# A change to a kernel

A Trainium2 kernel in raw Bass. Each change is traced through the code before it is run; then its result is given, and at the end why.

## The inputs

From the reference program:

~~~python
D_MODEL = 1024
BATCH = 1
SEQ = 256
DEPTH = 1
CHUNK = 64
N_META = 16
SB_BLOCK = 128
HEAD_DIM = 64
SB_HEADS = D_MODEL // 128
RW_HEADS = D_MODEL // 128
C_SB = SB_HEADS * HEAD_DIM
C_RW = RW_HEADS * HEAD_DIM
W_LORA = 64
A_LORA = 64
V_LORA = 32
G_LORA = 160
RW_COLS = 3 * C_RW + W_LORA + A_LORA + G_LORA
IN_COLS = 3 * C_SB + RW_COLS + 2 * D_MODEL
FFN_HIDDEN = ((8 * D_MODEL // 3 + 255) // 256) * 256
RMS_EPS = 1e-6
GN_EPS = 64e-5
GDN_HEADS = 4
GDN_DK = 128
GDN_DV = 128
HG_HEADS = 4
HG_DK = 128
HG_DV = 128
GDN_QK = GDN_HEADS * GDN_DK
GDN_V = GDN_HEADS * GDN_DV
HG_K = HG_HEADS * HG_DK
HG_V = HG_HEADS * HG_DV
D_MIX = GDN_V + HG_V
D_IN = 2 * GDN_QK + 2 * GDN_V + 2 * GDN_HEADS + 2 * HG_K + 2 * HG_V
CONV_K = 4
N_EXPERTS = 64
N_GROUPS = 8
TOPK_GROUPS = 4
TOP_K = 8
D_EXPERT = 256
D_SHARED = 256
ROUTE_SCALE = 2.5
MOE_BLOCK = 128
EPS = 1e-6
_drawn_inputs = setup_inputs
def setup_inputs(seed=0):
    out = dict(first_inputs(seed))
    for name, value in second_inputs(seed + 1).items():
        if name != "x":
            out[name + "_2"] = value
    return out
def setup_inputs(seed=0):
    import zlib
    import numpy as np
    out = dict(_drawn_inputs(seed))
    spreads = {}
    factors = {'ln_x_b': 2.996,
     'norm1_w_2': 4.291,
     'gdn_norm_w_2': 24.953,
     'hg_lb_2': 6.467,
     'hg_norm_w_2': 20.785,
     'final_norm_w_2': 8.74,
     'w_up': 2.712,
     'a0': 3.073,
     'norm2_w_2': 8.0,
     'router_bias_2': 6.68}
    for name, (base, spread) in spreads.items():
        noise = np.random.default_rng([zlib.crc32(name.encode()), seed]).standard_normal(out[name].shape)
        drawn = base * np.exp(spread * noise) if base else spread * noise
        out[name] = __import__('jax').numpy.asarray(drawn.astype(out[name].dtype))
    for name, factor in factors.items():
        out[name] = (out[name] * factor).astype(out[name].dtype)
    return out
~~~

## The kernel

This version passes the check below. Parts that the changes do not touch are left out, as marked.

~~~python
import numpy as np
import concourse.bass as bass
from concourse import mybir
from contextlib import ExitStack, nullcontext
F32 = mybir.dt.float32
F32R = mybir.dt.float32r
ALU = mybir.AluOpType
ACT = mybir.ActivationFunctionType
AX = mybir.AxisListType
P = 128
D = 1024
KD = D // P
N_META, SEQ = 16, 256
# ... lines 14 to 23 left out
T2 = SEQ
GH = 4
# ... lines 26 to 36 left out
    def __init__(self, nc, ctx, name, after=None):
        self.name = name
        self.sem = ctx.enter_context(nc.semaphore(name)) if after is None else after.sem
        self.first = self.value = 0 if after is None else after.value
    def count(self, n):
        return self.first + n
    def on(self, instruction, by=1):
        instruction.then_inc(self.sem, by)
        self.value += by
        return self.value
class Memory:
    def __init__(self, tensor, at, end):
        self.tensor, self.at, self.end = tensor, at, end
    def take(self, *shape):
        n = int(np.prod(shape))
        view = self.view(self.at, *shape)
        self.at += n
        assert self.at <= self.end, (self.at, self.end)
        return view
# ... lines 56 to 77 left out
def build(nc, a, out):
    ctx = ExitStack()
    with ctx:
# ... lines 81 to 89 left out
        def place_at(name, shape, at, dt=F32R):
            assert at % 8 == 0 and at + int(np.prod(shape[1:])) <= total
            return nc.alloc_sbuf_tensor_at(name, shape, dt, offset=BASE + 4 * at)
        bank = [ctx.enter_context(nc.psum_tensor(f"bank{i}", [P, 512], F32)) for i in range(8)]
# ... lines 94 to 96 left out
        ones = mem.take(P)
# ... lines 98 to 109 left out
        eps_rms, eps_gn, one_col = mem.take(1), mem.take(1), mem.take(1)
# ... lines 111 to 115 left out
        mod = mem.take(6 * KD)
# ... lines 117 to 119 left out
        def param(name, i=0):
            if name in ROWS0:
                r = ROWS0[name][0] + i
                return vec0[:, r:r + 1]
            r = ROWS1[name][0] + i
            return vec1[:, r:r + 1]
        pe_s = Signal(nc, ctx, "tensor_done")
        act_s = Signal(nc, ctx, "scalar_done")
        dve_s = Signal(nc, ctx, "vector_done")
# ... lines 129 to 133 left out
        V, S, G, T = nc.vector, nc.scalar, nc.gpsimd, nc.tensor
        def columns(w, a0, a1):
            return [(w[:, a0:a1].rearrange("(k p) c -> p k c", p=P), 0, a1 - a0)]
        plan = []
        w_in, w_in2 = a["w_in"][0], a["w_in_2"][0]
        edges = [0, 512, 1024, 1536, 2048, 2560, 3072, 3360]
        for c0, c1 in zip(edges, edges[1:]):
            plan.append((KD, c1 - c0, columns(w_in, c0, c1)))
        gate_slot = {}
        for i, c0 in enumerate((3360, 3872, 4384, 4896)):
# ... lines 144 to 148 left out
        RW_OUT = len(plan)
# ... lines 150 to 159 left out
        for n in range(0, FT, 4):
            rows = min(4, FT - n)
# ... lines 162 to 168 stand in the diff
            plan.append((KD, 512, columns(a["w_out_2"][0], 512 * n, 512 * n + 512)))
        ready_at, counts = [], [0] * RING
        for n, (_, _, parts) in enumerate(plan):
            counts[n % RING] += 16 * len(parts)
            ready_at.append(counts[n % RING])
        slot_freed = {}
        issued = [0]
        def slot(n):
            rows, width, _ = plan[n]
            return ring[:, n % RING, 0:rows * width].rearrange("p (k c) -> p k c", k=rows)
        def load_slots(sp, upto):
# ... lines 180 to 187 left out
        def await_slot(pe, n):
            pe.wait_ge(slot_ready[n % RING].sem, ready_at[n])
        CUT = 3
# ... lines 191 to 196 left out
        def project(sources, n, tiles, evacuate, first_slot, n_slots, parts, owner=lambda m: ("act", "dve")[m % 2], banks=8,
# ... lines 198 to 214 left out
            def operands(part):
# ... lines 216 to 219 left out
                s, c0, w, _ = tiles[i]
                rows = plan[s][0]
                return slot(s)[:, :, c0:c0 + w], w_hi[i % CUT][:, 0:rows, 0:w], w_lo[i % CUT][:, 0:rows, 0:w]
            with nc.Block() if block is None else nullcontext(block) as block:
                @block.sync
                def _(sp):
                    load_slots(sp, first_slot + n_slots + RING)
                    if "sp" in between:
                        between["sp"](sp)
                @block.scalar
                def _(act):
                    def cut(part):
                        if part[0] == "w":
                            await_slot(act, tiles[part[1]][0])
# ... lines 234 to 271 left out
                    def _(pool):
                        between["pool"](pool)
# ... lines 274 to 348 left out
        def put_in(engine, m, psum):
# ... lines 350 to 354 left out
            dst = (kT[:, m - 4, 0:T1] if m < 8 else vT[:, m - 8, :] if m < 12
# ... lines 356 to 538 left out
        two = lambda b: b[:, :].rearrange("p (a b) -> p a b", b=T2)
        MODC, ROUND = 512, 32
# ... lines 541 to 551 left out
        def ada_load(sp, slots, n):
            i = (n % ROUND) % len(slots)
            if n % ROUND >= len(slots):
                sp.wait_ge(s_ada.sem, n - len(slots) + 1)
            cb, k = n // KD, n % KD
            ada_ready[i].on(sp.dma_start(slots[i], a["w_ada_2"][0][k * P:k * P + P, cb * MODC:cb * MODC + MODC]), 16)
# ... lines 558 to 564 left out
        def ada_copy(act, slots, r, rows):
            act.wait_ge(s_ada.sem, ROUND * (r + 1))
            s_ada_row.on(S.activation(slots[0], rows[:, :], ACT.Copy))
# ... lines 568 to 585 left out
        IN_ATTENTION, IN_FRONT = 3, 16
        for i in range(4):
            slot_freed[gate_slot[i]] = s_side, SIDE.index(("gate", 4 * i + 3)) + 1
        slot_freed[SB_OUT] = s_side, SIDE.index(("part", KD - 1)) + 1
# ... lines 590 to 595 left out
        def side_tile(pe, t):
            kind, m = SIDE[t]
            n, col, x = (gate_slot[m // 4], m % 4, xnT) if kind == "gate" else (SB_OUT, m, y_sb)
            await_slot(pe, n)
            if IN_ATTENTION <= t < IN_FRONT:
                before = [i for i in range(IN_ATTENTION, t) if side_at[i] == side_at[t]]
                if before:
                    pe.wait_ge(s_sidec.sem, copied(before[-1]))
# ... lines 604 to 617 left out
            def _(pool):
                pool_s.on(G.memset(v_tok[:, 2, :], 0.0))
            @block.tensor
            def _(pe):
                for i, n in enumerate(NT_TOK):
                    for j in range(CT):
                        t = T.transpose(bank[i][0:n, j * P:j * P + P], vT[:, j, i * P:i * P + n], ident)
                    pe_s.on(t)
            @block.vector
            def _(dve):
                dve.wait_ge(pool_s.sem, pool_s.value)
                for i, n in enumerate(NT_TOK):
                    dve.wait_ge(pe_s.sem, pe_s.value - 2 + i)
                    dve_s.on(V.tensor_copy(v_tok[0:n, i, :], bank[i][0:n, :]))
# ... lines 632 to 644 left out
            def _(sp):
                for n in range(ROUND):
                    ada_load(sp, ada_w, n)
# ... lines 648 to 759 left out
            def _(sp):
                load_slots(sp, gate_slot[3] + 1)
            @block.gpsimd
            def _(pool):
                for ap in (vS[:, :, 0:CH], vS[:, :, CH + T1:CH + T1P], Q2[:, :, NCH - 1, :, :], K2[:, :, NCH - 1, :, :]):
                    pool.wait_ge(pool_s.sem, pool_s.on(G.memset(ap, 0.0)))
# ... lines 766 to 780 left out
            def _(act):
                for t in range(IN_ATTENTION, IN_ATTENTION + 5):
                    side_copy(act, t)
                act.wait_ge(dve_s.sem, dve_s.value)
                act_s.on(S.activation(sh[0:64, 8, :], sh[0:64, 8, :], ACT.Tanh))
                n = act_s.on(S.activation(g_in, g_in, ACT.Sigmoid))
# ... lines 787 to 849 left out
            def _(act):
                act.wait_ge(dve_s.sem, dve_s.value)
                act.wait_ge(act_s.sem, act_s.on(S.activation(grow, grow, ACT.Ln)))
                act_s.on(S.activation(grow, grow, ACT.Exp, scale=-0.5))
# ... lines 854 to 872 left out
            def _(act):
                for t in range(IN_ATTENTION + 8, IN_FRONT):
                    side_copy(act, t)
# ... lines 876 to 894 left out
        with nc.Block() as block:
            dve0, pe0, act0 = dve_s.value, pe_s.value, act_s.value
            @block.tensor
            def _(pe):
# ... lines 899 to 908 left out
                for ch in range(NCH):
                    if ch >= 2:
                        pe.wait_ge(act_s.sem, act0 + 2 * (ch - 1))
# ... lines 912 to 935 left out
        with nc.Block() as block:
            dve0, pe0, act0 = dve_s.value, pe_s.value, act_s.value
            @block.gpsimd
            def _(pool):
                for n in range(6):
                    for half in HALF:
                        pool.wait_ge(pool_s.sem, pool_s.on(G.tensor_copy(low2[half, n, :], lower[n][half, half])))
# ... lines 943 to 951 left out
            def _(act):
                for g in range(NCH):
                    act.wait_ge(pe_s.sem, pe0 + g + 1)
                    act_s.on(S.activation(L[:, group(g), :], four(bank[g]), ACT.Copy))
            @block.vector
            def _(dve):
                dve.wait_ge(pool_s.sem, pool_s.value)
                for g in range(NCH):
                    dve.wait_ge(act_s.sem, act0 + g + 1)
# ... lines 961 to 972 left out
            def _(act):
                for g in range(NCH):
                    act.wait_ge(pe_s.sem, pe0 + NCH + g + 1)
                    act_s.on(S.activation(Xs[:, group(g), :], four(bank[g]), ACT.Copy))
# ... lines 977 to 1008 left out
                def products(b, left, right):
                    for q in range(CT):
                        for half in HALF:
                            mm = T.matmul(b[half, q * CH:q * CH + CH], left(half, q), right(half, q), start=True, stop=True)
                    return mm
# ... lines 1014 to 1193 left out
        AT_HID = AT_FMEM + 12 * T2
# ... lines 1195 to 1199 left out
        parts = (x_hi, x_lo, [place_at(f"merge_w_hi{i}", [P, KD, P], AT_HID + i * D) for i in range(CUT)],
                 [place_at(f"merge_w_lo{i}", [P, KD, P], AT_HID + (CUT + i) * D) for i in range(CUT)])
# ... lines 1202 to 1228 left out
        def cut_piece(act, r):
            n, src = piece(r)
            await_slot(act, n)
# ... lines 1232 to 1292 left out
        with nc.Block() as block:
# ... lines 1294 to 1352 left out
            def _(act):
                act.wait_ge(s_normed.sem, s_normed.value)
            merged0 = dve_s.value
            project([y_rw[:, :, N_META:T1], None], T2,
                    [(RW_OUT, m * P, P, 0) for m in range(KD)] + [(W_OUT + m // 4, (m % 4) * P, P, 1) for m in range(KD)],
                    merge, RW_OUT, 3, parts, owner=lambda m: "dve", rows_from=KD, block=block,
# ... lines 1359 to 1367 left out
        LOW = KD * T2 + 12 * (3 + T2) + 5 * GH * T2
# ... lines 1369 to 1371 left out
        xT = hT[:, :, N_META:T1]
        low = Memory(second_kept, 0, LOW)
        ht = low.take(KD, T2)
        raw2 = low.take(12, 3 + T2)
        proj_b = low.take(5, GH, T2)
        gate_a, f_b, i_b, q_b, gate_b = (proj_b[:, i] for i in range(5))
        o_all = view(LOW, KD, T2)
# ... lines 1379 to 1407 left out
        s_x2lo = Signal(nc, ctx, "second_x_lo_ready", after=s_ryc)
        s_bahi = Signal(nc, ctx, "beta_gate_weights_split", after=s_st)
        s_strsq = Signal(nc, ctx, "stream_out_squares", after=s_state)
        s_stracc = Signal(nc, ctx, "stream_out_squares_added", after=s_lm)
        s_strn = Signal(nc, ctx, "stream_out_norm", after=s_w)
# ... lines 1413 to 1415 left out
        block = ffn_stack.enter_context(nc.Block())
        @block.sync
        def _(sp):
            load_slots(sp, W_IN2 + RING)
# ... lines 1420 to 1509 left out
        def _(pool):
# ... lines 1511 to 1518 left out
            for j in range(1, KD):
                pool.wait_ge(s_strsq.sem, s_strsq.count(j + 1))
# ... lines 1521 to 1523 left out
        def second_gains_dve(dve):
            c0 = ROWS0["norm1_w_2"][0]
# ... lines 1526 to 1548 left out
        def second_norm_act(act):
# ... lines 1550 to 1558 left out
            s_root2.on(S.activation(rs_in, bank[0][:, 0:T2], ACT.Sqrt, bias=eps_in, scale=1.0 / D))
            for m in range(KD):
# ... lines 1561 to 1567 stand in the diff
        MIX2 = (total - AT_MIX2) // 8 * 8
        m2 = Memory(place_at("mixer2_memory", [P, MIX2], AT_MIX2, F32), 0, MIX2)
        qkv = m2.take(12, T2)
        gcB = m2.take(GH, T2)
        beB = m2.take(GH, T2)
# ... lines 1573 to 1575 left out
        ealog = m2.take(1)
        row_t = m2.take(T2)
# ... lines 1578 to 1584 stand in the diff
        s_silu2 = Signal(nc, ctx, "conv_silu")
        s_sqr = Signal(nc, ctx, "qk_squares")
        s_ssq = Signal(nc, ctx, "qk_square_sums")
        s_qln = Signal(nc, ctx, "qk_log_sums")
# ... lines 1589 to 1594 left out
        s_wide = Signal(nc, ctx, "rows_spread")
        s_widec = Signal(nc, ctx, "rows_spread_copied")
        s_cols = Signal(nc, ctx, "rows_turned")
# ... lines 1598 to 1605 stand in the diff
                for i in range(2):
# ... lines 1607 to 1610 left out
                s_ba.on(mm)
# ... lines 1612 to 1626 stand in the diff
                pe.wait_ge(s_qln.sem, 4)
                for i, rows in enumerate((rows_g, rows_b)):
                    for h in range(GH):
# ... lines 1630 to 1636 stand in the diff
                        t = T.transpose(bank[6][:, (2 * i + c) * GH:(2 * i + c) * GH + GH], rows[0:GH, c * P:c * P + P], ident[0:GH, 0:GH])
                s_cols.on(t)
        def front_act(act, m):
# ... lines 1640 to 1655 stand in the diff
                s_row_act.on(S.activation(rows_g[0:GH, :], rows_g[0:GH, :], ACT.Exp, scale=-1.0))
                act.wait_ge(s_row_act.sem, 3)
                s_row_act.on(S.activation(rows_g[0:GH, :], rows_g[0:GH, :], ACT.Ln, bias=one_col[0:GH, :]))
# ... lines 1659 to 1669 stand in the diff
                s_bound.on(S.activation(e_hg, e_hg, ACT.Exp))
                act.wait_ge(s_qln.sem, 4)
# ... lines 1672 to 1683 stand in the diff
                        if j == 3:
                            s_conv.on(V.tensor_scalar(qkv[:, c, :], raw2[:, c, 3:3 + T2], w, None, ALU.mult))
                        else:
# ... lines 1687 to 1713 stand in the diff
                s_bound.on(V.reciprocal(lb1, lb1))
                dve.wait_ge(s_bound.sem, s_bound.count(6))
# ... lines 1716 to 1727 stand in the diff
                dve.wait_ge(s_row_dve.sem, 1)
                s_row_dve.on(V.tensor_tensor(rows_g[0:GH, :], rows_g[0:GH, :], t, ALU.add))
                dve.wait_ge(s_row_dve.sem, 2)
# ... lines 1731 to 1752 stand in the diff
# ... lines 1753 to 1762 left out
        Xc, Tc, Lc, LMc = (small_of(LM2, 256 * i, B32) for i in range(4))
        WWc, W5, W6 = small_of(WW2, 0, B32), small_of(WW2, 256, B32), small_of(WW2, 512, 64)
# ... lines 1765 to 1774 left out
        with nc.Block() as block:
# ... lines 1776 to 1782 stand in the diff
# ... lines 1783 to 1792 left out
# ... lines 1793 to 1800 stand in the diff
                    for c in range(2):
                        dve_s.on(V.tensor_scalar(Dm[:, 2 * h + c, :], gcB[:, h, c * P:c * P + P], cols[:, c, h:h + 1], 0.0,
# ... lines 1803 to 1819 left out
            def _(dve):
                dve.wait_ge(act_s.sem, act0 + 1)
# ... lines 1822 to 1840 left out
            def _(pe):
                pe.wait_ge(dve_s.sem, marks["n2"])
                for q in range(2):
# ... lines 1844 to 1849 stand in the diff
# ... lines 1850 to 1855 left out
                dve.wait_ge(dve_s.sem, dve_s.on(V.tensor_tensor(Tc, Lc, wide(near_lower[:, 0, :], ALL, 2 * GH), ALU.mult)))
# ... lines 1857 to 1862 stand in the diff
                    act_s.on(S.activation(L2[:, 4 * q:4 * q + 4, :], pair(bank[q]), ACT.Copy))
            @block.gpsimd
            def _(pool):
                pool_s.on(G.memset(Tm2[0:64, :, 0:64], 0.0))
                pool.wait_ge(dve_s.sem, marks["cut"])
                pool.wait_ge(pe_s.sem, marks["turned"] + 1)
                pool_s.on(G.memset(X2, 0.0))
        s_lm2 = Signal(nc, ctx, "delta_level_blocks")
# ... lines 1871 to 1885 stand in the diff
                    n, g = todo2[i]
                    if i >= 2:
                        dve.wait_ge(s_w2.sem, i - 1)
                    s_lm2.on(V.tensor_tensor(LMc[:, part_of(g), :], Lc[:, part_of(g), :], wide(near_lower[:, n, :], ALL, 4), ALU.mult))
# ... lines 1890 to 1903 stand in the diff
                    s_grown.on(V.tensor_copy(Tm2[b, :, b], Tc[b]))
# ... lines 1905 to 1907 left out
            def _(pe):
                def products(to, left, right, g):
                    for q in range(4):
                        for b in B:
                            mm = T.matmul(to[b, q * B32:q * B32 + B32], left[b, 4 * g + q, :], right[b, 4 * g + q, :], start=True, stop=True)
                    return mm
                def block_product(i):
# ... lines 1915 to 1958 stand in the diff
                        act.wait_ge(s_xw2.sem, i - 1)
                    s_wc2.on(S.activation(WWc[:, part_of(g), :], compact(bank[g]), ACT.Copy))
# ... lines 1961 to 1964 left out
                for lo, hi in ((B[0], B[1]), (B[2], B[3])):
                    s_far2c.on(S.activation(X2[lo, :, hi], strip(bank[0], B32)[lo], ACT.Copy, scale=-1.0))
                act.wait_ge(s_far2.sem, s_far2.count(3))
# ... lines 1968 to 1973 stand in the diff
# ... lines 1974 to 1981 left out
        with nc.Block() as block:
            @block.sync
            def _(sp):
                for n in range(ROUND + 22, ROUND + 30):
                    ada_load(sp, ada_w2, n)
# ... lines 1987 to 2006 left out
            def _(pe):
                turn(pe, 0)
            @block.tensor
            def _(pe):
                pe.wait_ge(dve_s.sem, marks["rhs"])
                for h in range(GH):
                    mm = T.matmul(bank[0][:, h * P:h * P + P], X2[:, 2 * h, :], RR[:, h, :], start=True, stop=True)
                pe_s.on(mm)
# ... lines 2015 to 2032 left out
            def _(act):
                act.wait_ge(pe_s.sem, pe_s.value - 1)
                act_s.on(S.activation(S2, pair(bank[1]), ACT.Copy))
                s_gate_a.on(S.activation(q_sig, mats(q_b), ACT.Sigmoid))
                turned(act, 0)
# ... lines 2038 to 2046 left out
            def _(dve):
                dve.wait_ge(s_gate_a.sem, s_gate_a.count(2))
                for h in range(GH):
                    s_gate_d.on(V.tensor_scalar(f_b[:, h, :], f_b[:, h, :], lb1[:, h:h + 1], lb[:, h:h + 1], ALU.mult, ALU.add))
            @block.vector
            def _(dve):
                dve.wait_ge(pe_s.sem, pe_s.value)
                vt = vtok.rearrange("p (h c) t -> p h c t", c=2)
                dve.wait_ge(dve_s.sem, dve_s.on(V.tensor_tensor(RR, vt[:, :, 1, :], pair(bank[3]), ALU.subtract)))
# ... lines 2056 to 2080 left out
            def _(pe):
                pe.wait_ge(s_gate_a.sem, s_gate_a.count(4))
                turn(pe, 1)
            @block.vector
            def _(dve):
                for h in range(GH):
                    s_gate_d.on(V.tensor_scalar(kB[:, h, :], kB[:, h, :], lb1[:, h:h + 1], None, ALU.mult))
                dve.wait_ge(s_gate_a.sem, s_gate_a.count(3))
                s_gate_d.on(V.tensor_tensor(mats(q_b), mats(q_b), q_sig, ALU.mult))
# ... lines 2090 to 2099 left out
        def gated_norm(o, sq, norm, gate, gain, dst, per_head, beside={}):
            with nc.Block() as block:
                @block.vector
                def _(dve):
                    dve_s.on(V.tensor_tensor(sq, o, o, ALU.mult))
# ... lines 2105 to 2126 left out
                def _(dve):
# ... lines 2128 to 2131 left out
                    dve.wait_ge(dve_s.sem, dve_s.on(V.tensor_tensor(dst, dst, gate, ALU.mult)))
# ... lines 2133 to 2152 left out
        def rest_of_round(sp):
            for n in range(ROUND + 30, 2 * ROUND):
                ada_load(sp, ada_w2, n)
            sp.wait_ge(s_ada_turn.sem, 2)
# ... lines 2157 to 2168 stand in the diff
        s_qk = Signal(nc, ctx, "level_operands")
# ... lines 2170 to 2176 left out
        with nc.Block() as block:
            @block.sync
            def _(sp):
                for n in range(2 * ROUND + 6, 3 * ROUND):
                    ada_load(sp, ada_w2, n)
            @block.vector
            def _(dve):
# ... lines 2184 to 2234 left out
                c0 = ROWS0["norm2_w_2"][0]
# ... lines 2236 to 2238 left out
            def _(act):
# ... lines 2240 to 2252 left out
                act.wait_ge(s_a.sem, 4)
# ... lines 2254 to 2262 stand in the diff
                for r in range(1, 5):
# ... lines 2264 to 2268 left out
            def _(pe):
# ... lines 2270 to 2274 left out
                    s_a.on(mm)
# ... lines 2276 to 2281 stand in the diff
                for m in range(2 * GH):
# ... lines 2283 to 2296 left out
                for t in range(NEAR, 7):
# ... lines 2298 to 2300 left out
                    near_products(Kb[t % 2], Qb[t % 2], bank[2 + t % 2])
# ... lines 2302 to 2307 stand in the diff
                    T.matmul(bank[6 + h // 2][:, o + P:o + T2], itok[:, 2 * h, :], cross[:, h, :], start=True, stop=False)
# ... lines 2309 to 2312 left out
            def _(act):
                act.wait_ge(s_a.sem, 10)
                for q in range(2):
                    act_s.on(S.activation(oB[:, 2 * q:2 * q + 2, :], two(bank[6 + q]), ACT.Copy))
# ... lines 2317 to 2349 left out
        take = lambda name, shape, dt: ctx.enter_context(nc.sbuf_tensor(name, shape, dt))
# ... lines 2351 to 2496 left out
        with nc.Block() as block:
            @block.vector
            def _(dve):
                marks["late squares"] = dve_s.on(V.tensor_tensor(wsq, oB, oB, ALU.mult))
            @block.scalar
            def _(act):
                s_lnhi.on(S.activation(out2_hi[:, 0:GH, :], o_all[:, 0:GH, :], ACT.Copy))
            @block.vector
            def _(dve):
                dve.wait_ge(s_lnhi.sem, s_lnhi.count(1))
                s_olo.on(V.tensor_tensor(out2_lo[:, 0:GH, :], o_all[:, 0:GH, :], out2_hi[:, 0:GH, :].bitcast(F32), ALU.subtract), GH)
            @block.tensor
            def _(pe):
                pe.wait_ge(dve_s.sem, marks["late squares"])
                for h in range(GH):
                    mm = T.matmul(bank[7][:, 0:T2], ones, wsq[:, h, :], start=(h == 0), stop=(h == GH - 1))
                marks["late sum"] = pe_s.on(mm)
            mixed0 = dve_s.value
            project([None], T2, [(W_OUT2 + m // 4, (m % 4) * P, P, 0) for m in range(KD)], mixer_out, W_OUT2, 2,
# ... lines 2516 to 2518 left out
                    owner=lambda m: "dve", late={0: s_olo}, block=block, together=3,
# ... lines 2520 to 2587 left out
        with nc.Block() as block:
# ... lines 2589 to 2942 left out
            def _(dve):
                def rest_of(n):
# ... lines 2945 to 2947 left out
                    V.tensor_tensor(w_lo[:, n % 4, :], raw_w[:, k % RAW, :], w_hi[:, n % 4, :].bitcast(F32),
                                    ALU.subtract).then_inc(s_lo.sem, 1)
# ... lines 2950 to 2961 left out
                def hidden_lo(e):
                    dve.wait_ge(s_hhi.sem, e + 1)
                    V.tensor_tensor(hid_lo[:, :, :].rearrange("p f t -> p (f t)"), esig,
                                    hid_hi[:, :, :].rearrange("p f t -> p (f t)").bitcast(F32), ALU.subtract).then_inc(s_hlo.sem, 1)
                def got_lo(i, q):
                    dve.wait_ge(s_got_hi.sem, 4 * i + q + 1)
                    dve.wait_ge(s_got_p.sem, 4 * i + q + 1)
                    V.tensor_tensor(xm_lo[:, 2 * q:2 * q + 2, :], pair_dims(bank[GOT_BANK[q]])[:, :, 0:P],
                                    xm_hi[:, 2 * q:2 * q + 2, :].bitcast(F32), ALU.subtract).then_inc(s_got_lo.sem, 1)
                def out_lo(half, ready):
                    cut = slice(half * 512, half * 512 + 512)
                    dve.wait_ge(s_yhi.sem, ready + half)
                    V.tensor_tensor(y_lo[:, cut], bank[5 + half][:, :], y_hi[:, cut].bitcast(F32), ALU.subtract).then_inc(s_ylo.sem, 1)
# ... lines 2975 to 3155 left out
            def _(sp):
                for c in range(2):
                    sp.wait_ge(s_last.sem, tail_at["out"][c])
                    stored.on(sp.dma_start(out[0, c * P:c * P + P, :], tail_x[:, c, :]), 16)
                sp.wait_ge(stored.sem, stored.value)
# ... lines 3161 to 3179 left out
~~~

## The check

Each version is built for the chip and then run in the instruction-level simulator with its race detector on. The run must end, and the outputs must be finite and agree with the reference within bounds. A version can fail by a data race, a semaphore race, a deadlock, NaN or inf, wrong values, a read of memory that it has not written, or a refusal by the build. The simulator fills memory that was never written with NaN and refuses most reads of bytes that still belong to an earlier tile.

## Change 1, to the kernel above

~~~diff
--- before.py
+++ after.py
@@ -162,7 +162,7 @@
             plan.append((rows, D, [(a["w_ffn_out"][0][n * P:(n + rows) * P, :].rearrange("(k p) c -> p k c", p=P), 0, D)]))
         W_IN2 = len(plan)
         edges2 = [0, 512, 1024, 1536, 2048]
-        for c0 in [0, 512, 1024, 1536, 2056, 2568, 3080, 3592]:
+        for c0 in [0, 512, 1024, 2056, 2568, 3080, 1536, 3592]:
             plan.append((KD, 512, columns(w_in2, c0, c0 + 512)))
         W_OUT2 = len(plan)
         for n in range(2):
@@ -1561,7 +1561,7 @@
                 act.wait_ge(s_t2.sem, s_t2.count(m + 1))
                 s_x2hi.on(S.activation(x2_hi[:, m, :], ht[:, m, :], ACT.Identity, bias=mod[:, m:m + 1]))
         def put_in2(engine, m, psum):
-            dst = raw2[:, m, 3:3 + T2] if m < 12 else proj_b[:, (m - 12) // 4, m % 4, :]
+            dst = raw2[:, m, 3:3 + T2] if m < 12 else proj_b[:, 1 + (m - 12) // 4, m % 4, :]
             if engine is nc.scalar:
                 return S.activation(dst, psum, ACT.Copy)
             return V.tensor_copy(dst, psum)
@@ -1578,7 +1578,31 @@
         ada_w2 = [m2.take(MODC) for _ in range(6)]
         B32 = 32
         near, near_lower = m2.take(6, B32), m2.take(5, B32)
-        assert m2.at <= MIX2
+        x2_low = m2.take(GH, T2)
+        x2_row = lambda k: x2_low[:, k, :] if k < GH else o_all[:, k, :]
+        s_x2 = Signal(nc, ctx, "second_x_rows")
+        s_late = Signal(nc, ctx, "late_gate_tile")
+        s_latec = Signal(nc, ctx, "late_gate_tile_copied")
+        LATE_GATE = W_IN2 + 6
+        LATE_BANK = (7, 4, 5, 4, 4, 6, 7, 6)
+        for i in range(2):
+            slot_freed[LATE_GATE + i] = s_late, 4 * (i + 1)
+        late_steps = iter([(t, k) for t in range(8) for k in range(KD)])
+        def late_gate_steps(pe, count):
+            for _ in range(count):
+                t, k = next(late_steps)
+                if k == 0:
+                    await_slot(pe, LATE_GATE + t // 4)
+                    before = [i for i in range(t) if LATE_BANK[i] == LATE_BANK[t]]
+                    if before:
+                        pe.wait_ge(s_latec.sem, before[-1] + 1)
+                mm = T.matmul(bank[LATE_BANK[t]][:, 0:T2], slot(LATE_GATE + t // 4)[:, k, (t % 4) * P:(t % 4) * P + P], x2_row(k),
+                              start=(k == 0), stop=(k == KD - 1))
+                if k == KD - 1:
+                    s_late.on(mm)
+        def late_gate_copy(act, t):
+            act.wait_ge(s_late.sem, t + 1)
+            s_latec.on(S.activation((gate_a, gate_b)[t // 4][:, t % 4, :], bank[LATE_BANK[t]][:, 0:T2], ACT.Copy))
         two = lambda b: b[:, :].rearrange("p (a b) -> p a b", b=T2)
         s_conv = Signal(nc, ctx, "conv_taps")
         s_csig = Signal(nc, ctx, "conv_sigmoid")
@@ -1598,8 +1622,13 @@
         act_in2, dve_in2 = act_s.value, dve_s.value
         pair_of = lambda ap, p: ap[:, 2 * p:2 * p + 2, :]
         raw_of = lambda p: raw2[:, 2 * p:2 * p + 2, 0:T2]
-        SUMS_AT = {6: 0, 9: 1, 22: 2, 23: 3}
-        LOGS_AT = {20: (0, 1), 24: (2, 3)}
+        CONV_AT = {3: 0, 6: 1, 8: 2, 11: 3, 13: 4, 16: 5}
+        CSIG_AT = {m + 1: p for m, p in CONV_AT.items()}
+        SILU_AT = {m + 2: p for m, p in CONV_AT.items()}
+        SQUARE_AT = {m + 3: p for m, p in CONV_AT.items() if p < 4}
+        SUMS_AT = {8: 0, 11: 1, 13: 2, 19: 3}
+        SUMS_BANK = (6, 7, 5, 6)
+        LOGS_AT = {18: (0, 1, 2), 20: (3,)}
         def front_pe(pe, m):
             if m == 1:
                 pe.wait_ge(s_bahi.sem, s_bahi.count(2))
@@ -1612,15 +1641,16 @@
             if m in SUMS_AT:
                 p = SUMS_AT[m]
                 pe.wait_ge(s_sqr.sem, p + 1)
-                if p >= 2:
-                    pe.wait_ge(s_qln.sem, p - 1)
+                if p == 3:
+                    pe.wait_ge(s_qln.sem, 1)
                 for i in range(2):
-                    mm = T.matmul(bank[6 + p % 2][:, i * T2:i * T2 + T2], ones, raw2[:, 2 * p + i, 0:T2], start=True, stop=True)
+                    mm = T.matmul(bank[SUMS_BANK[p]][:, i * T2:i * T2 + T2], ones, raw2[:, 2 * p + i, 0:T2], start=True, stop=True)
                 s_ssq.on(mm)
-            if m == 16:
+            if m == 19:
                 pe.wait_ge(s_stracc.sem, s_stracc.count(KD - 1))
-                s_strn.on(T.matmul(bank[5][:, 0:T2], ones, ht[:, 0, :], start=True, stop=True))
-            if m == 28:
+                pe.wait_ge(s_qln.sem, 2)
+                s_strn.on(T.matmul(bank[7][:, 0:T2], ones, ht[:, 0, :], start=True, stop=True))
+            if m == 21:
                 pe.wait_ge(s_strn.sem, s_strn.count(2))
                 pe.wait_ge(s_row_dve.sem, 4)
                 pe.wait_ge(s_beta.sem, 1)
@@ -1630,7 +1660,7 @@
                         mm = T.matmul(bank[(6, 7, 5, 4)[2 * i + h // 2]][:, (h % 2) * T2:(h % 2) * T2 + T2], row_sel[0:GH, h, :],
                                       rows[0:GH, :], start=True, stop=True)
                     s_wide.on(mm)
-            if m == 31:
+            if m == 23:
                 pe.wait_ge(s_widec.sem, 2)
                 for i, rows in enumerate((rows_g, rows_b)):
                     for c in range(2):
@@ -1640,16 +1670,23 @@
             if m == 3:
                 act.wait_ge(s_ba.sem, 1)
                 s_beta.on(S.activation(rows_b[0:GH, :], bank[4][0:GH, 0:T2], ACT.Sigmoid))
-            if 4 <= m <= 19 and (m - 4) % 3 == 0:
-                p = (m - 4) // 3
+            if 1 <= m < 5:
+                for j in (2 * m - 2, 2 * m - 1):
+                    s_x2.on(S.activation(x2_row(j), ht[:, j, :], ACT.Identity, bias=mod[:, j:j + 1]))
+            if m in SQUARE_AT:
+                p = SQUARE_AT[m]
+                act.wait_ge(s_silu2.sem, p + 1)
+                s_sqr.on(S.activation(raw_of(p), pair_of(qkv, p), ACT.Square))
+            if m in CSIG_AT:
+                p = CSIG_AT[m]
                 act.wait_ge(s_conv.sem, 8 * (p + 1))
                 s_csig.on(S.activation(raw_of(p), pair_of(qkv, p), ACT.Sigmoid))
-            if 8 <= m < 12:
-                for j in (2 * m - 16, 2 * m - 15):
-                    if j == 0:
-                        act.wait_ge(s_x2lo.sem, s_x2lo.count(KD))
-                    s_strsq.on(S.activation(ht[:, j, :], xT[:, j, :], ACT.Square))
-            if m == 19:
+            if 5 <= m < 13:
+                j = m - 5
+                if j == 0:
+                    act.wait_ge(s_x2lo.sem, s_x2lo.count(KD))
+                s_strsq.on(S.activation(ht[:, j, :], xT[:, j, :], ACT.Square))
+            if m == 18:
                 s_row_act.on(S.activation(ealog[0:GH, :], alog, ACT.Exp))
                 s_row_act.on(S.activation(rows_g[0:GH, :], bank[4][0:GH, T2:2 * T2], ACT.Abs, bias=dtb))
                 act.wait_ge(s_row_act.sem, 2)
@@ -1659,11 +1696,16 @@
             if m in LOGS_AT:
                 for p in LOGS_AT[m]:
                     act.wait_ge(s_ssq.sem, p + 1)
-                    s_qln.on(S.activation(raw_of(p), two(bank[6 + p % 2]), ACT.Ln, bias=eps_rms))
+                    s_qln.on(S.activation(raw_of(p), two(bank[SUMS_BANK[p]]), ACT.Ln, bias=eps_rms))
             if m == 20:
                 act.wait_ge(s_strn.sem, s_strn.count(1))
-                s_strn.on(S.activation(ht[:, 1, :], bank[5][:, 0:T2], ACT.Ln, bias=eps_rms, scale=1.0 / D))
-            if m == 25:
+                s_strn.on(S.activation(ht[:, 1, :], bank[7][:, 0:T2], ACT.Ln, bias=eps_rms, scale=1.0 / D))
+            if m == 22:
+                act.wait_ge(s_wide.sem, 2)
+                for i, dst in enumerate((gcB, beB)):
+                    for q in range(2):
+                        s_widec.on(S.activation(dst[:, 2 * q:2 * q + 2, :], two(bank[(6, 7, 5, 4)[2 * i + q]]), ACT.Copy))
+            if m == 21:
                 act.wait_ge(s_strn.sem, s_strn.count(2))
                 s_strn.on(S.activation(ht[:, 1, :], ht[:, 1, :], ACT.Exp, scale=-0.5))
                 act.wait_ge(s_bound.sem, s_bound.count(3))
@@ -1672,12 +1714,15 @@
                 for i in range(2):
                     s_qrs.on(S.activation(raw2[:, 4 * i:4 * i + 4, 0:T2], raw2[:, 4 * i:4 * i + 4, 0:T2], ACT.Exp, scale=-0.5))
         def front_dve(dve, m):
-            if 3 <= m <= 18 and m % 3 == 0:
-                p = m // 3 - 1
+            if m in SILU_AT:
+                p = SILU_AT[m]
+                dve.wait_ge(s_csig.sem, p + 1)
+                s_silu2.on(V.tensor_tensor(pair_of(qkv, p), pair_of(qkv, p), raw_of(p), ALU.mult))
+            if m in CONV_AT:
+                p = CONV_AT[m]
                 if p == 0:
                     dve.wait_ge(pool_s.sem, pool_marks["pad"])
-                dve.wait_ge(act_s.sem, act_in2 + p + 1)
-                dve.wait_ge(dve_s.sem, dve_in2 + p + 1)
+                dve.wait_ge(act_s.sem, act_in2 + 2 * p + 2)
                 for j in (3, 2, 1, 0):
                     for c in (2 * p, 2 * p + 1):
                         w = param("conv_w_2", 12 * j + c)
@@ -1687,27 +1732,20 @@
                             dve.wait_ge(s_conv.sem, s_conv.value - 1)
                             s_conv.on(V.scalar_tensor_tensor(out=qkv[:, c, :], in0=raw2[:, c, j:j + T2], scalar=w,
                                                              in1=qkv[:, c, :], op0=ALU.mult, op1=ALU.add))
-            if 5 <= m <= 20 and (m - 5) % 3 == 0:
-                p = (m - 5) // 3
-                dve.wait_ge(s_csig.sem, p + 1)
-                s_silu2.on(V.tensor_tensor(pair_of(qkv, p), pair_of(qkv, p), raw_of(p), ALU.mult))
-                if p < 4:
-                    dve.wait_ge(s_silu2.sem, p + 1)
-                    s_sqr.on(V.tensor_tensor(raw_of(p), pair_of(qkv, p), pair_of(qkv, p), ALU.mult))
-            if m == 19:
+            if m == 17:
                 r0 = ROWS0["hg_lb_2"][0]
                 a0_, a1_ = vec0[:, r0:r0 + GH], vec0[:, r0 + GH:r0 + 2 * GH]
                 s_bound.on(V.tensor_tensor(lb, a0_, a1_, ALU.max))
                 dve.wait_ge(s_bound.sem, s_bound.count(1))
                 s_bound.on(V.tensor_tensor(e_hg[:, 0:GH], a0_, lb, ALU.subtract))
                 s_bound.on(V.tensor_tensor(e_hg[:, GH:2 * GH], a1_, lb, ALU.subtract))
-            if m == 23:
+            if m == 2:
                 for i in range(6):
                     u = ident if i == 0 else upper[i - 1]
                     V.tensor_reduce(near[:, i, :], u.rearrange("p (j c) -> p c j", c=B32), AX.X, ALU.add)
                 for i in range(5):
                     V.tensor_reduce(near_lower[:, i, :], lower[i].rearrange("p (j c) -> p c j", c=B32), AX.X, ALU.add)
-            if m == 26:
+            if m == 22:
                 dve.wait_ge(s_bound.sem, s_bound.count(4))
                 s_bound.on(V.tensor_tensor(lb1, e_hg[:, 0:GH], e_hg[:, GH:2 * GH], ALU.add))
                 dve.wait_ge(s_bound.sem, s_bound.count(5))
@@ -1716,12 +1754,7 @@
                 s_bound.on(V.tensor_tensor(lb, e_hg[:, 0:GH], lb1, ALU.mult))
                 dve.wait_ge(s_bound.sem, s_bound.count(7))
                 s_bound.on(V.tensor_scalar(lb1, lb, -1.0, 1.0, ALU.mult, ALU.add))
-            if m in (29, 30):
-                dve.wait_ge(s_strn.sem, s_strn.count(3))
-                for j in range(4 * (m - 29), 4 * (m - 29) + 4):
-                    V.scalar_tensor_tensor(out=xT[:, j, :], in0=xT[:, j, :], scalar=param("norm_final", j), in1=ht[:, 1, :],
-                                           op0=ALU.mult, op1=ALU.mult)
-            if m == 21:
+            if m == 19:
                 t = row_t[0:GH, :]
                 dve.wait_ge(s_row_act.sem, 4)
                 s_row_dve.on(V.tensor_scalar(t, bank[4][0:GH, T2:2 * T2], dtb, 0.0, ALU.add, ALU.max))
@@ -1731,22 +1764,18 @@
                 s_row_dve.on(V.tensor_scalar(t, rows_g[0:GH, :], ealog[0:GH, :], -1.0, ALU.mult, ALU.mult))
                 dve.wait_ge(s_row_dve.sem, 3)
                 s_row_dve.on(V.tensor_tensor_scan(rows_g[0:GH, :], reset128[0:GH, :], t, 0.0, ALU.mult, ALU.add))
-            if m == 27:
+            if m == 22:
                 dve.wait_ge(s_qrs.sem, 1)
                 s_qkn.on(V.scalar_tensor_tensor(out=qkv[:, 0:4, :], in0=qkv[:, 0:4, :], scalar=P ** -0.5,
                                                 in1=raw2[:, 0:4, 0:T2], op0=ALU.mult, op1=ALU.mult))
-            if m == 28:
+            if m == 23:
                 dve.wait_ge(s_qrs.sem, 2)
                 s_qkn.on(V.tensor_tensor(qkv[:, 4:8, :], qkv[:, 4:8, :], raw2[:, 4:8, 0:T2], ALU.mult))
-            if m == 30:
-                dve.wait_ge(s_wide.sem, 2)
-                for i, dst in enumerate((gcB, beB)):
-                    for q in range(2):
-                        s_widec.on(V.tensor_copy(dst[:, 2 * q:2 * q + 2, :], two(bank[(6, 7, 5, 4)[2 * i + q]])))
-            if m == 31:
+            if m == 23:
                 dve.wait_ge(s_cols.sem, 1)
                 dve_s.on(V.tensor_copy(cols, bank[6][:, 0:4 * GH].rearrange("p (a b) -> p a b", b=GH)))
-        project([None], T2, [(W_IN2 + m // 4, (m % 4) * P, P, 0) for m in range(32)], put_in2, W_IN2, 8,
+        project([None], T2, [(W_IN2 + m // 4, (m % 4) * P, P, 0) for m in range(24)], put_in2, W_IN2, 6,
+                owner=lambda m: "act", parts=
                 (x2_hi, x2_lo, w2_hi, w2_lo), banks=4, late={0: s_x2lo}, block=block, together=2,
                 between={"pe": front_pe, "act": front_act, "dve": front_dve,
                          "act_first": second_norm_act, "dve_first": second_norm_dve})
@@ -1776,7 +1805,7 @@
             pe0, act0, dve0 = pe_s.value, act_s.value, dve_s.value
             @block.sync
             def _(sp):
-                for n in range(ROUND, ROUND + 22):
+                for n in range(ROUND, ROUND + 6):
                     ada_load(sp, ada_w2, n)
             @block.tensor
             def _(pe):
@@ -1793,8 +1822,10 @@
                 for h in range(GH):
                     t = T.transpose(bank[6][:, h * P:h * P + P], k2[:, h, 0:P], ident)
                 pe_s.on(t)
-                for n in range(ROUND, ROUND + 16):
-                    ada_use(pe, ada_w2, n, bank[7])
+                pe.wait_ge(s_x2.sem, KD)
+                late_gate_steps(pe, KD)
+                pe.wait_ge(act_s.sem, act0 + 5)
+                late_gate_steps(pe, 7)
             @block.vector
             def _(dve):
                 for h in range(GH):
@@ -1844,6 +1875,7 @@
                     for i in range(4):
                         t = T.transpose(bank[q][:, i * P:i * P + P], X2[:, 4 * q + i, :], ident)
                     pe_s.on(t)
+                late_gate_steps(pe, 9)
             marks["turned"] = pe_s.value - 1
             @block.vector
             def _(dve):
@@ -1857,6 +1889,8 @@
                 dve_s.on(V.tensor_tensor(Tc, wide(near[:, 0, :], ALL, 2 * GH), Tc, ALU.subtract))
             @block.scalar
             def _(act):
+                for t in range(2):
+                    late_gate_copy(act, t)
                 for q in range(2):
                     act.wait_ge(pe_s.sem, marks["turned"] + q)
                     act.wait_ge(dve_s.sem, marks["lower", q])
@@ -1871,15 +1905,21 @@
         s_w2 = Signal(nc, ctx, "delta_block_times_inverse")
         s_wc2 = Signal(nc, ctx, "delta_block_times_inverse_copied")
         s_xw2 = Signal(nc, ctx, "delta_corrections")
-        s_x2 = Signal(nc, ctx, "delta_inverse_updated")
+        s_inv2 = Signal(nc, ctx, "delta_inverse_updated")
         s_grown = Signal(nc, ctx, "delta_inverse_spread", after=s_sum2)
         s_far2 = Signal(nc, ctx, "delta_far_products", after=s_root2)
         s_far2c = Signal(nc, ctx, "delta_far_products_copied", after=s_x2hi)
         todo2 = [(n, g) for n in range(1, 5) for g in range(2)]
         part_of = lambda g: slice(4 * g, 4 * g + 4)
         compact = lambda b: b[:, 0:4 * B32].rearrange("p (m c) -> p m c", c=B32)
+        second_half = lambda b: b[:, T2:2 * T2]
         strip = lambda b, w: b[:, 0:2 * GH * w].rearrange("p (m c) -> p m c", c=w)
         with nc.Block() as block:
+            @block.sync
+            def _(sp):
+                for n in range(ROUND + 6, ROUND + 22):
+                    ada_load(sp, ada_w2, n)
+                load_slots(sp, len(plan))
             @block.vector
             def _(dve):
                 def mask(i):
@@ -1890,14 +1930,16 @@
                 def update(i):
                     n, g = todo2[i]
                     dve.wait_ge(s_xw2.sem, i + 1)
-                    s_x2.on(V.tensor_tensor(Xc[:, part_of(g), :], Xc[:, part_of(g), :], compact(bank[2 + g]), ALU.subtract))
-                    s_x2.on(V.tensor_tensor(Tc[:, part_of(g), :], Tc[:, part_of(g), :], compact(bank[4 + g]), ALU.subtract))
+                    s_inv2.on(V.tensor_tensor(Xc[:, part_of(g), :], Xc[:, part_of(g), :], compact(bank[2 + g]), ALU.subtract))
+                    s_inv2.on(V.tensor_tensor(Tc[:, part_of(g), :], Tc[:, part_of(g), :], compact(second_half(bank[2 + g])), ALU.subtract))
+                    V.scalar_tensor_tensor(out=xT[:, i, :], in0=xT[:, i, :], scalar=param("norm_final", i), in1=ht[:, 1, :],
+                                           op0=ALU.mult, op1=ALU.mult)
                 for i in range(len(todo2) + 2):
                     if i < len(todo2):
                         mask(i)
                     if i >= 2:
                         update(i - 2)
-                dve.wait_ge(s_x2.sem, 2 * len(todo2))
+                dve.wait_ge(s_inv2.sem, 2 * len(todo2))
                 for b in B:
                     s_grown.on(V.tensor_copy(X2[b, :, b], Xc[b]))
                 for b in B[0:2]:
@@ -1915,44 +1957,51 @@
                     n, g = todo2[i]
                     pe.wait_ge(s_lm2.sem, i + 1)
                     if i >= 2:
-                        pe.wait_ge(s_x2.sem, 2 * (i - 1))
+                        pe.wait_ge(s_inv2.sem, 2 * (i - 1))
                         pe.wait_ge(s_wc2.sem, i - 1)
                     s_w2.on(products(bank[g], LMc, Xc, g))
                 def corrections(i):
                     n, g = todo2[i]
                     pe.wait_ge(s_wc2.sem, i + 1)
                     if i >= 2:
-                        pe.wait_ge(s_x2.sem, 2 * (i - 1))
+                        pe.wait_ge(s_inv2.sem, 2 * (i - 1))
                     products(bank[2 + g], Tc, WWc, g)
-                    s_xw2.on(products(bank[4 + g], WWc, Tc, g))
+                    s_xw2.on(products(second_half(bank[2 + g]), WWc, Tc, g))
                 for i in range(len(todo2) + 1):
                     if i < len(todo2):
                         block_product(i)
                     if i >= 1:
                         corrections(i - 1)
-                pe.wait_ge(s_x2.sem, 2 * len(todo2))
+                        for n in range(ROUND + 2 * i - 2, ROUND + 2 * i):
+                            ada_use(pe, ada_w2, n, bank[7])
+                late_gate_steps(pe, 2)
+                pe.wait_ge(s_inv2.sem, 2 * len(todo2))
                 for m in range(2 * GH):
                     for lo, hi in ((B[0], B[1]), (B[2], B[3])):
                         mm = T.matmul(bank[6][lo, m * B32:m * B32 + B32], L2[hi, m, lo], Xc[hi, m, :], start=True, stop=True)
                 s_far2.on(mm)
+                late_gate_steps(pe, 2)
                 pe.wait_ge(s_far2c.sem, s_far2c.count(2))
                 for m in range(2 * GH):
                     T.matmul(bank[1][B[1], m * B32:m * B32 + B32], W5[B[0], m, :], Tc[B[0], m, :], start=True, stop=True)
                     for lo in (B[0], B[2]):
                         mm = T.matmul(bank[0][lo, m * B32:m * B32 + B32], Tc[lo, m, :], W5[lo, m, :], start=True, stop=True)
                 s_far2.on(mm)
+                late_gate_steps(pe, 2)
                 pe.wait_ge(s_grown.sem, s_grown.count(7))
                 pe.wait_ge(s_far2c.sem, s_far2c.count(4))
                 low_, high_ = slice(0, 64), slice(64, P)
                 for m in range(2 * GH):
                     mm = T.matmul(bank[2][low_, m * 64:m * 64 + 64], L2[high_, m, low_], X2[high_, m, high_], start=True, stop=True)
                 s_far2.on(mm)
+                late_gate_steps(pe, 2)
                 pe.wait_ge(s_far2c.sem, s_far2c.count(5))
                 for m in range(2 * GH):
                     mm = T.matmul(bank[3][low_, m * 64:m * 64 + 64], Tm2[low_, m, low_], W6[low_, m, :], start=True, stop=True)
                 s_far2.on(mm)
             @block.scalar
             def _(act):
+                late_gate_copy(act, 2)
                 for i, (n, g) in enumerate(todo2):
                     act.wait_ge(s_w2.sem, i + 1)
                     if i >= 2:
@@ -1968,6 +2017,7 @@
                 s_far2c.on(S.activation(W6[0:64], strip(bank[2], 64)[0:64], ACT.Copy))
                 act.wait_ge(s_far2.sem, s_far2.count(4))
                 s_far2c.on(S.activation(X2[0:64, :, 64:P], strip(bank[3], 64)[0:64], ACT.Copy, scale=-1.0))
+                late_gate_copy(act, 3)
         AT_LATE = 7 * GH * T2
         late_mem = Memory(m2b.tensor, AT_LATE, MIX2B)
         kB, bcum, q_sig = late_mem.take(GH, T2), late_mem.take(GH, T2), late_mem.take(2 * GH, P)
@@ -2157,12 +2207,16 @@
             for n in range(2 * ROUND, 2 * ROUND + 6):
                 ada_load(sp, ada_w2, n)
         def end_of_round(pe):
+            late_gate_steps(pe, KD)
             for n in range(ROUND + 24, 2 * ROUND):
                 ada_use(pe, ada_w2, n, bank[7])
             ada_turn(pe, ada_w2, 1, bank[6])
+        def end_of_round_act(act):
+            ada_copy(act, ada_w2, 1, bank[7])
+            late_gate_copy(act, 4)
         gated_norm(oAh, WW2.rearrange("p a b c -> p (a b c)").rearrange("p (h t) -> p h t", h=GH), gcB, gate_a,
                    lambda h: param("gdn_norm_w_2"), o_all[:, 0:GH, :], True,
-                   beside={"sync": rest_of_round, "tensor": end_of_round, "scalar": lambda act: ada_copy(act, ada_w2, 1, bank[7]),
+                   beside={"sync": rest_of_round, "tensor": end_of_round, "scalar": end_of_round_act,
                            "vector": lambda dve: ada_add(dve, 1, bank[6]), "gpsimd": clear_operands})
         s_e = Signal(nc, ctx, "level_exponents")
         s_ee = Signal(nc, ctx, "level_decays")
@@ -2254,9 +2308,14 @@
                 for h in (0, 64):
                     s_far.on(S.activation(acc[h:h + B32, :, h + B32:h + 64],
                                           bank[1][h:h + B32, 0:2 * GH * B32].rearrange("p (m c) -> p m c", c=B32), ACT.Copy))
+                late_gate_copy(act, 5)
                 for t in range(4, 7):
                     decays(t)
+                    if t == 5:
+                        late_gate_copy(act, 6)
+                late_gate_copy(act, 7)
                 ada_copy(act, ada_w2, 2, bank[5])
+                act.wait_ge(s_latec.sem, 8)
                 act_s.on(S.activation(o_all[:, GH:2 * GH, :], gate_b, ACT.Sigmoid))
             @block.gpsimd
             def _(pool):
@@ -2276,6 +2335,7 @@
                 def pieces(i):
                     for n in range(2 * ROUND + 4 * i, 2 * ROUND + 4 * i + 4):
                         ada_use(pe, ada_w2, n, bank[5])
+                    late_gate_steps(pe, 3)
                 near_products(flat(kB), flat(q_b), bank[3])
                 pieces(0)
                 pe.wait_ge(s_qk.sem, 2)
@@ -2302,6 +2362,7 @@
                     pieces(t + 1)
                 pe.wait_ge(s_far.sem, s_far.count(4))
                 pe.wait_ge(s_acc.sem, 8)
+                pe.wait_ge(s_latec.sem, 8)
                 for h in range(GH):
                     o = (h % 2) * T2
                     T.matmul(bank[6 + h // 2][:, o:o + P], itok[:, 2 * h, :], acc[:, 2 * h, :], start=True, stop=True)
~~~

### Trace

1. Hunks in order.
- The `w_in_2` plan moves columns 1536 (gate_a) to plan index 6. gate_b stays at 7.
- `put_in2` index gains 1.
- `x2_low` (GH x T2), signals `s_x2`, `s_late`, `s_latec`, `LATE_BANK`, `late_gate_steps` and `late_gate_copy` are added.
- Front schedule tables and hooks are rewritten. Squares, spread copies and all evacuations move to ScalarE. The projection shrinks to 24 tiles and 6 slots.
- `ada_load` and `ada_use` pieces move to the level block.
- Late gate tiles go on PE in four later blocks, with ScalarE copies.
- Old `s_x2` becomes `s_inv2`. Corrections move from bank 4+g to the second half of bank 2+g. The `xT` scaling moves to `update`.

2. Plan and destinations. Slots are 0, 512, 1024 (convolution), 2056, 2568, 3080, then 1536, 3592. Tiles 12..23 go to `1 + (m - 12) // 4` = 1, 2, 3, which are f_b, i_b, q_b. Late tiles 0..3 use slot W_IN2+6 into gate_a, and 4..7 use W_IN2+7 into gate_b. This agrees with the old contents.

3. Late step count. Calls give 8+7 (second block), 9, then 2+2+2+2, then 8 in `end_of_round`, then 3 per `pieces`. `pieces(i)` covers four of 32 `ada` indices, so it has eight calls and 24 steps. The total is 64, so the iterator ends exactly. Copies are t=0,1; 2; 3; 4; 5,6,7: eight.

4. Late operands. `x2_row(j)` is written at `1 <= m < 5` for j = 0..7 as `ht + mod`, the expression that fills `x2_hi`. PE waits `s_x2` >= KD first. ScalarE writes the squares of `xT` into `ht` only from m=5, after `s_x2lo` KD. Are rows 4..7 of `o_all` destroyed early? The first gated norm writes `o_all[:, 0:GH, :]` only. The sigmoid into `o_all[:, GH:2 * GH, :]` follows `act.wait_ge(s_latec.sem, 8)`, which follows the last PE read.

5. Convolution chain, p=0: tiles 0,1 are evacuated by ScalarE, so `act_in2 + 2` is the right count. Taps run at DVE 3, sigmoid at ACT 4, product at DVE 5, square at ACT 6, sum at PE 8. For p=3 they are 11, 12, 13, 14, 19. `raw_of(p)` is overwritten by the square only after `s_silu2` p+1. DVE no longer waits `s_silu2` itself; its later read of `qkv` waits `s_qrs`, reached through square, sum, Ln and Exp.

6. Sum banks 6, 7, 5, 6. Sum 3 on bank 6 waits `s_qln` >= 1, the Ln of sum 0. The stream sum on bank 7 waits `s_qln` >= 2. The row spread at m=21 uses 6, 7, 5, 4 behind `pe.wait_ge(s_qln.sem, 4)`, `s_strn` 2, `s_row_dve` 4 and `s_beta` 1. That covers every earlier reader.

7. Can the hooks close a cycle? ACT 18 needs sums 0..2 (PE 13). PE 19 needs ACT 18 and 14. DVE 19 needs ACT 18. ACT 20 needs PE 19. PE 21 needs ACT 20 and DVE 19. ACT 21 needs DVE 17. ACT 22 needs PE 21. DVE 22 needs ACT 21. PE 23 needs ACT 22, and DVE 23 needs PE 23. Each edge goes to a smaller index or to PE's same index. The exact place of the PE hook beside a pair (`together=2`) is left out; PE 19 waiting on ACT 18 needs tile 18 signalled before hook 19. The printed order shows no cycle, though this stays a residual risk.

8. Second block. Tile 0 uses bank 7, formerly the `ada` bank there. Tile 1 starts in bank 4 after `act0 + 5`; the copies it counts are left out. The following PE section, behind `marks["n2"]`, adds 9 steps: one finishes tile 1, eight make tile 2 in bank 5. ScalarE then waits `s_late` 2 before the L2 copies; PE needs nothing from those to reach it. Only six `ada` loads are issued there, and the first six slots of a round take no wait in `ada_load`.

9. Level block. Loads ROUND+6..ROUND+21 wait for at most `s_ada` = 53-6+1 = 48, which is ROUND+16. PE uses 2 pieces for each i = 1..8, 16 in all, so that is reached. Bank 7 was released by `late_gate_copy(act, 0)` a section earlier.

10. Does the shared bank 2+g break a product? Both products are `start=True, stop=True`, so no sum relies on the bits that a start clears; the Trainium skill's PSUM page says only bits are cleared, not data. DVE `update` reads both halves after `s_xw2`, attached to the second product; matmuls complete in program order (the skill's TensorE page). Trip i=2 rewrites bank 2 only after `s_inv2` >= 2, both reads of trip 0; trip 7 waits 12, covering trip 5. No bank collision remains.

11. Tile 3 in bank 4 waits `s_latec` 2; bank 4 is no longer used by corrections. Its last two steps precede the last far product, and `late_gate_copy(act, 3)` ends ScalarE's section. Tile 2 in bank 5 is copied first there.

12. `load_slots(sp, len(plan))`: the new projection asks for W_IN2+6+RING. RING is left out. With 3, plan entry W_IN2+9 needs slot W_IN2+6 freed at `s_late` 4, reached by PE in this same block. With 4 the call adds nothing. With 2 it would need `s_late` 8 and stall. The call's placement after tile 3 fits 3, but the constant is not printed.

13. The moved `xT` scaling: i runs 0..7, one row each, and `ht[:, 1, :]` was finished by ACT 21 in an earlier block, so the dropped `s_strn` wait is covered. Whether another buffer takes over `ht` in between is left out.

14. `end_of_round`: tile 4 in bank 4 waits `s_latec` 4, given at the previous level block. ScalarE copies the `ada` row, then tile 4, and PE's `ada_turn` follows; no cycle. Which bank the gated norm sums into is left out.

15. Last block. Tile 5 (bank 6) ends in `pieces(2)`. Tile 7 starts in `pieces(5)` and waits `s_latec` 6, given before `decays(4)`. Tile 6 also ends in `pieces(5)`; its copy follows `decays(5)`. Tile 7 ends in `pieces(7)`, reached at t=6, whose decay precedes `late_gate_copy(act, 7)`. PE then waits `s_latec` 8 before output products write banks 6 and 7. No deadlock.

16. Build. `take` asserts against its end, so dropping the separate assert loses nothing. Growth is 4 KiB per partition and three semaphores; neither total can be formed. New instructions are ScalarE reads of PSUM and SBUF, and matmuls into half a bank, all legal. DVE reads one PSUM operand per correction.

17. Weighing. Counts, banks and releases close in the printed lines. Remaining doubts include hook placement, RING and space, none shown to fail. The riskiest access is the output product into bank 6 or 7 of the last block, closed by `pe.wait_ge(s_latec.sem, 8)`. A pass is forecast.

Verdict before the run: it passes the check (chance of passing: 71 in 100).

### Result

The version passed the check. It also gave the right result on a Trainium2 chip.

## Why change 1 passed

A near version failed with a data race:

~~~text
RaceCondition: Single-core race (core 0)
READ(mixer2_kept_4662) without proper synchronization with prior op WRITE(mixer2_kept_4662) which is Activation instruction #460, but this READ is only synchronized with Activation instructions through #459.
Prior Instruction I-9610 : ACT Activation wait:S[late_gate_tile]>=8 out=[dt.float32@mixer2_kept_4662_set+10020:[[12324, 128], [1, 256]]] in=[dt.float32@bank6_set:[[512, 128], [1, 256]], 0, 1, 0] func=ActivationFunctionType.Copy  update:S[late_gate_tile_copied]++1
[cut]
~~~

From that version to this one:

~~~diff
--- before.py
+++ after.py
@@ -2316,4 +2316,5 @@
                 late_gate_copy(act, 7)
                 ada_copy(act, ada_w2, 2, bank[5])
+                act.wait_ge(s_latec.sem, 8)
                 act_s.on(S.activation(o_all[:, GH:2 * GH, :], gate_b, ACT.Sigmoid))
             @block.gpsimd
~~~

The easiest place to break is the last ScalarE section. `late_gate_copy(act, 7)` writes `gate_b[:, 3, :]` from bank 6. Then, with only `ada_copy` between, ScalarE itself reads all of `gate_b` in `act_s.on(S.activation(o_all[:, GH:2 * GH, :], gate_b, ACT.Sigmoid))`. Queue order does not make that write visible to the read.

The added `act.wait_ge(s_latec.sem, 8)` does: `s_latec` rises by one per completed copy, and eight copies are issued in all, so 8 means that every row has landed.

The near version lacks only this line. Its message names the write: Activation #460, waiting `late_gate_tile` >= 8 and reading bank 6, which fits only t = 7 (`LATE_BANK[7]` is 6). The reader is not named; it is likely the sigmoid, covered only through #459.

The deciding rule, that a same-engine read after a write needs a completion wait or an explicit drain between them, comes from the message taken with the one added line, since the printed part of the message does not show the reader's engine. The Trainium skill's VectorE page supports it: a ScalarE accumulator output used as the next op's `scale` was measured stale without a semaphore. Whether this plain activation would read stale on a chip was not run.

The trace in hindsight. The forecast was right. Recounted: 15 + 9 + 8 + 8 + 24 = 64 late steps, eight copies, `53-6+1 = 48`, and 4096 bytes of growth.

The reasons miss the real risk. Step 4 quotes the ScalarE wait on 8, but only for overwriting `o_all` after PE's reads; no step tests `gate_b` written and then read on ScalarE. Step 17 picks the PE wait on banks 6 and 7 instead.

Steps 7, 8, 12, 13 and 14 leaned on left-out lines: hook placement, what `act0 + 5` counts, RING, reuse of `ht`, the norm's bank. The pass settles that none of these fails the check, and that space and semaphores suffice; it does not give RING's value.

To carry over. When a change moves the writes of a buffer onto the engine that later reads it in the same block, check that a wait or an explicit drain on this engine covers the last write before the read, even though both sit on one queue.
